# A change to a kernel

A Trainium2 kernel in raw Bass. Each change is traced through the code before it is run; then its result is given, and at the end why.

## The inputs

From the reference program:

~~~python
D_MODEL = 1024
BATCH = 1
SEQ = 512
DEPTH = 2
N_MIXERS = 2
N_POOL_LAYERS = (DEPTH + N_MIXERS - 1) // N_MIXERS
N_MLA_LAYERS = DEPTH // N_MIXERS
EXPAND = 2
POOL_WIDTH = EXPAND * D_MODEL
POOL_WINDOWS = (2, 4, 8, 16)
N_POOL_GROUPS = len(POOL_WINDOWS)
POOL_GROUP = POOL_WIDTH // N_POOL_GROUPS
N_HEADS = 16
QK_NOPE_DIM = 128
QK_ROPE_DIM = 64
QK_HEAD_DIM = QK_NOPE_DIM + QK_ROPE_DIM
V_HEAD_DIM = 128
Q_LORA_RANK = 384
KV_LORA_RANK = 256
MLA_WIDTH = N_HEADS * V_HEAD_DIM
MLA_IN_WIDTH = Q_LORA_RANK + KV_LORA_RANK + QK_ROPE_DIM + MLA_WIDTH
ROPE_THETA = 10000.0
Q_BLOCK = 128
EPS = 1e-6
DEPTH_2 = 1
CHUNK = 64
SGU_CHUNK = 128
HEAD_DIM = 64
D_ATTN = D_MODEL // 2
N_ATTN_HEADS = D_ATTN // HEAD_DIM
D_SGU = D_MODEL // 2
SGU_GROUP_DIM = 64
N_SGU_GROUPS = D_SGU // SGU_GROUP_DIM
D_MIX = D_ATTN + D_SGU
D_IN = 3 * D_ATTN + N_ATTN_HEADS + 2 * D_SGU
D_FF = -(-8 * D_MODEL // (3 * 256)) * 256
_drawn_inputs = setup_inputs
def setup_inputs(seed=0):
    out = dict(first_inputs(seed))
    for name, value in second_inputs(seed + 1).items():
        if name != "x":
            out[name + "_2"] = value
    return out
def setup_inputs(seed=0):
    import zlib
    import numpy as np
    out = dict(_drawn_inputs(seed))
    spreads = {}
    factors = {'pool_norm': 3.101,
     'pool_scale': 4.881,
     'mla_norm': 8.0,
     'mla_q_norm': 8.0,
     'mla_kv_norm': 8.0,
     'sgu_ln_g_2': 5.489,
     'sgu_ln_b_2': 32.084}
    for name, (base, spread) in spreads.items():
        noise = np.random.default_rng([zlib.crc32(name.encode()), seed]).standard_normal(out[name].shape)
        drawn = base * np.exp(spread * noise) if base else spread * noise
        out[name] = __import__('jax').numpy.asarray(drawn.astype(out[name].dtype))
    for name, factor in factors.items():
        out[name] = (out[name] * factor).astype(out[name].dtype)
    return out
~~~

## The kernel

This version passes the check below. Parts that the changes do not touch are left out, as marked.

~~~python
from contextlib import ExitStack
import numpy as np
import concourse.bass as bass
from concourse import mybir
P = 128
S = 512
NB = S // P
D = 1024
DC = D // P
POOL_W = 2048
WINDOWS = (2, 4, 8, 16)
PAD = max(WINDOWS)
PC = POOL_W // P
PG = PC // len(WINDOWS)
HEADS, NOPE, ROPE, VD = 16, 128, 64, 128
HALF = ROPE // 2
# ... lines 17 to 19 left out
GH = P // HALF
GROUPS = HEADS // GH
FOX_HEADS, FOX_D = 8, 64
FOX_PAIRS = FOX_HEADS // 2
D_ATTN = FOX_HEADS * FOX_D
SGU_G, SGU_D = 8, 64
D_SGU = SGU_G * SGU_D
AC = D_ATTN // P
SC = D_SGU // P
SGU_HALF = 64
FF = 2816
FC = FF // P
EPS = 1e-6
MASKED = -1e30
ROW = [P * b * (b + 1) // 2 for b in range(NB + 1)]
COLUMN = [sum(S - P * c for c in range(b)) for b in range(NB + 1)]
SCORE_BANK = (0, 0, 1, 2)
SCORE_AT = (0, P, 0, 0)
TWO_PI = 6.283185307179586
TWO_PI_PARTS = (6.28125, 0.0019340515136718750, 1.2556659146e-06)
# ... lines 40 to 46 stand in the diff
              ("heads", 5 * GROUPS - 1), ("mla_out", PC), ("mix_qk", 9), ("mix_v", 4), ("mix_z", 8),
              ("mix_out", DC), ("ffn_up", 2 * FC), ("ffn_down", FC))
TILE = {name: sum(n for _, n in TILE_SIZES[:i]) for i, (name, _) in enumerate(TILE_SIZES)}
# ... lines 50 to 58 stand in the diff
UNITS = [(kind, g, j) for g in range(GROUPS) for tile in GROUP_TILES for kind, j in tile]
UNIT = {u: i for i, u in enumerate(UNITS)}
UNIT_BANK = [(4 + i) % 8 for i in range(10)] + [6, 7, 5, 6] + [6 + i % 2 for i in range(14, len(UNITS))]
CHUNKS_OF = {"k": KC, "q": QC, "rope": QC}
def unit_place(kind, j):
    for i, tile in enumerate(GROUP_TILES):
        if (kind, j) in tile:
            before = tile[:tile.index((kind, j))]
            return i, 0 if kind == "v" else sum(CHUNKS_OF[k] for k, _ in before)
# ... lines 68 to 70 left out
def sweep(engine, n, tail=0, first=0):
    turn_1, turns = max(1, -(-first // RING)), (n - tail) // RING
    done = min(turn_1 * RING, n)
    for unit in range(first, done):
        yield 0, unit
    if turns > turn_1 + 1:
        with engine.Fori(turn_1, turns) as turn:
            for j in range(RING):
                yield turn, j
        done = turns * RING
    for unit in range(done, n):
        yield 0, unit
def starts(turn, j, n):
    return isinstance(turn, int) and j < n
class NormSemaphores:
    def __init__(self, sem, stage, before, common):
# ... lines 87 to 94 stand in the diff
    def __init__(self, sem, kind):
        self.scores = sem(f"{kind}_scores")
        self.peaks = sem(f"{kind}_peaks")
        self.exped = sem(f"{kind}_exped")
        self.transposed = sem(f"{kind}_transposed")
        self.prob_t_hi = sem(f"{kind}_prob_t_hi")
        self.prob_t_lo = sem(f"{kind}_prob_t_lo")
        self.weighted = sem(f"{kind}_weighted")
        self.out = sem(f"{kind}_out")
def build(nc, x_in, stream, columns, counts_in, positions, rows_in, w_s, spill, out):
    f32, f32r, i32 = mybir.dt.float32, mybir.dt.float32r, mybir.dt.int32
# ... lines 106 to 109 left out
    with ctx:
        def sem(name):
            return ctx.enter_context(nc.semaphore(name))
        def sb(name, shape, dtype=f32):
            return ctx.enter_context(nc.sbuf_tensor(name, shape, dtype))
        def place(kib, name, shape, dtype=f32):
            with ExitStack() as s:
                if kib:
                    s.enter_context(nc.sbuf_tensor(f"below_{name}", [P, int(kib * 256)], f32))
                return s.enter_context(nc.sbuf_tensor(name, shape, dtype))
# ... lines 120 to 124 left out
        cols = sb("cols", [P, N_COLUMNS])
        counts = sb("counts", [P, PAD])
        gain12 = sb("gain12", [P, DC])
        ident = sb("ident", [P, P])
# ... lines 129 to 134 left out
        inv = sb("inv", [P, S])
# ... lines 136 to 141 left out
        b_f = sb("b_f", [P, FOX_HEADS])
# ... lines 143 to 184 left out
        ln_g, ln_b = place(72, "ln_g", [P, D_SGU]), place(74, "ln_b", [P, D_SGU])
# ... lines 186 to 190 left out
        c_parts = place(128, "c_parts", [FOX_HEADS, 4, S], f32r)
        ws_raw, ws_lo = place(141, "ws_raw", [P, SGU_G * P]), place(141, "ws_lo", [P, SGU_G * P], f32r)
        ws_hi = place(76, "ws_hi", [P, SGU_G * P], f32r)
# ... lines 194 to 199 left out
        sgu_hi, sgu_lo = (place(48 + 8 * i, f"sgu_{i}", [P, SC, S], f32r) for i in range(2))
        attn_sq, attn_sqsum = place(64, "attn_sq", [P, FOX_PAIRS, S]), place(72, "attn_sqsum", [P, S])
        attn_inv, mixed = place(74, "attn_inv", [P, S]), place(76, "mixed", [P, 2, S])
        ffn_xg_hi, ffn_xg_lo = (place(104 + 16 * i, f"ffn_xg_{i}", [P, DC, S], f32r) for i in range(2))
# ... lines 204 to 211 stand in the diff
            at = COLUMNS[name] + k
            return cols[:, at:at + 1]
        tile_loaded = [sem(f"tile_loaded_{i}") for i in range(RAW)]
        tile_hi, tile_lo, tile_used = sem("tile_hi"), sem("tile_lo"), sem("tile_used")
        cols_in, small_in, ln_in = sem("cols_in"), sem("small_in"), sem("ln_in")
        patterns, made = sem("patterns"), sem("made")
# ... lines 218 to 224 stand in the diff
        pooled_hi_done, pooled_lo_done = sem("pooled_hi_done"), sem("pooled_lo_done")
        z_silu = sem("z_silu")
        half_tile = sem("half_tile")
        y_ready = sem("y_ready")
        y_hi_done, y_lo_done = sem("y_hi_done"), sem("y_lo_done")
        chunk_done = sem("chunk_done")
# ... lines 231 to 240 left out
        mla, fox = HeadSemaphores(sem, "mla_head"), HeadSemaphores(sem, "fox_head")
# ... lines 242 to 252 left out
        ws_in, ws_cut, ws_hi_done, ws_lo_done = sem("ws_in"), sem("ws_cut"), sem("ws_hi_done"), sem("ws_lo_done")
        sgu_mixed, sgu_gated = sem("sgu_mixed"), sem("sgu_gated")
        branch_squared, branch_prepared, branch_inv_done, branch_scaled = (sem(n) for n in ("branch_squared", "branch_prepared", "branch_inv_done", "branch_scaled"))
        branch_t, sgu_hi_done, sgu_lo_done = sem("branch_t"), sem("sgu_hi_done"), sem("sgu_lo_done")
# ... lines 257 to 263 stand in the diff
        def ends_tile(u):
            return GROUP_TILES[unit_place(u[0], u[2])[0]][-1] == (u[0], u[2])
        def wait_unit(engine, u):
            if ends_tile(u):
                engine.wait_ge(tile_used, unit_tile(u) + 1)
            else:
# ... lines 270 to 282 stand in the diff
            sp.dma_start(raw[:, 0, :], stream[0]).then_inc(tile_loaded[0], 16)
            for i in range(4):
                sp.dma_start(x[:, 2 * i:2 * i + 2, :], x_in[:, 2 * i:2 * i + 2, :]).then_inc(x_loaded[i], 16)
            sp.dma_start(raw[:, 1, :], stream[1]).then_inc(tile_loaded[1], 16)
            def load(turn, j):
                if not starts(turn, j, RAW):
                    sp.wait_ge(tile_lo, turn * RING + (j - RAW + 1))
                    sp.dma_start(raw[:, j % RAW, :], stream[turn * RING + j]).then_inc(tile_loaded[j % RAW], 16)
            def rope_rows(g, part, halves):
                if part == 0:
                    sp.wait_ge(turned_hi_done, 2 * g + 2)
                else:
                    sp.wait_ge(turned_lo_done, 2 * g + 2)
                for i in halves:
                    source, at = (turned_hi, turned_lo)[part], HALF * (2 * part + i)
                    for h in range(GH):
                        sp.dma_start(plain(rope_q[at:at + HALF, g % 2, h, :]),
                                     plain(source[HALF * h:HALF * h + HALF, i, :])).then_inc(rope_q_in, 16)
            for turn, j in sweep(sp, TILE["heads"]):
                load(turn, j)
            for i in range(5 * GROUPS):
                load(0, TILE["heads"] + i)
                if i < 4:
                    rope_rows(0, i // 2, (i % 2,))
                elif i >= 8 and (i - 3) % 5 < 2:
# ... lines 308 to 316 stand in the diff
            pool.memset(mask[:], 0.0).then_inc(patterns, 1)
            pool.memset(upper[:], 1.0).then_inc(patterns, 1)
            pool.wait_ge(patterns, 3)
            pool.affine_select(out=ident[:], in_=ident[:], compare_op=ALU.not_equal, fill=1.0, base=0,
# ... lines 321 to 330 left out
            low_tiles(TILE["mla_out"] + RING)
# ... lines 332 to 335 left out
            for step, blocks in enumerate(((0, 1), (2, 3), (0, 1), (2, 3))):
# ... lines 337 to 340 left out
                for b in blocks:
                    if step < 2:
                        pool.wait_ge(ln_centred, b + 1)
                        if b == 0:
                            pool.wait_ge(ln_in, 32)
                        pool.tensor_tensor(zv[:, b, :], zv[:, b, :], ln_g[:], ALU.mult).then_inc(ln_gained, 1)
                        pool.wait_ge(ln_gained, b + 1)
                        pool.tensor_tensor(zv[:, b, :], zv[:, b, :], ln_b[:], ALU.add).then_inc(zvn_ready, 1)
                    else:
# ... lines 350 to 359 stand in the diff
            def settle(instruction):
                own[0] += 1
                instruction.then_inc(asteps, 1)
                act.wait_ge(asteps, own[0])
            def split_tile(stage, turn, j):
                t = TILE[stage] + j + AHEAD
# ... lines 366 to 368 left out
                if not starts(turn, t, RING):
                    act.wait_ge(tile_used, turn * RING + (t - RING + 1))
                act.activation(w_hi[:, t % RING, :], raw[:, t % RAW, :], ACT.Copy).then_inc(tile_hi, 1)
            def norm_in_chunk(n, k, xg, sq, sqsum, gain):
                act.wait_ge(n.x_ready, k + 1)
                act.activation(xg[:, k, :], x[:, k, :], ACT.Copy, scale=gain(k)).then_inc(n.xg_hi, 1)
                if k >= 3:
                    act.wait_ge(n.summed, k - 2)
                act.activation(sq[:, k % 2, :] if k else sqsum[:], x[:, k, :], ACT.Square).then_inc(n.squared, 1)
            def norm_root(n):
                act.wait_ge(n.prepared, n.before + 1)
                act.activation(inv[:], mean_sq[:], ACT.Sqrt).then_inc(n.inv, 1)
            act.dma_start(cols[:], columns).then_inc(cols_in, 16)
            act.dma_start(counts[:], counts_in).then_inc(small_in, 16)
            act.dma_start(b_f[:], rows_in[:, 0:FOX_HEADS]).then_inc(small_in, 16)
# ... lines 384 to 386 left out
            for k in range(DC):
                act.wait_ge(x_loaded[k // 2], 16)
                act.activation(pool_xg_hi[:, k, :], x[:, k, :], ACT.Copy, scale=col("pool_norm", k)).then_inc(n.xg_hi, 1)
            split_tile("pool_u", 0, -2)
            for k in range(DC):
                if k >= 3:
                    act.wait_ge(n.summed, k - 2)
                act.activation(pool_sq[:, k % 2, :] if k else pool_sqsum[:], x[:, k, :], ACT.Square).then_inc(n.squared, 1)
                if k == 3:
                    split_tile("pool_u", 0, -1)
            for n in range(PC):
# ... lines 398 to 400 left out
                else:
                    act.wait_ge(pooled_ready, n)
                    act.activation(pooled_hi[:, n - 1, :], pooled[:, (n - 1) % 2, :], ACT.Copy).then_inc(pooled_hi_done, 1)
            for n in range(PC):
# ... lines 405 to 409 left out
                if n == 0:
                    act.wait_ge(pooled_ready, PC)
                    act.dma_start(pos_i[:], positions).then_inc(pos_in, 16)
                    act.activation(pooled_hi[:, PC - 1, :], pooled[:, (PC - 1) % 2, :], ACT.Copy).then_inc(pooled_hi_done, 1)
# ... lines 414 to 418 left out
            def y_high(k, before=0):
                act.wait_ge(mla.out if before else y_ready, k + 1)
                act.activation(y_hi[:, k, :], z[:, k, :], ACT.Copy).then_inc(y_hi_done, 1)
# ... lines 422 to 435 left out
            def unit_high(u):
                kind, g, j = u
                if u == ("k", 0, 0):
                    act.wait_ge(x_spilled, 16)
                target = {"k": k_hi, "q": q_hi, "v": v_hi}[kind]
                wait_unit(act, u)
                act.activation(target[:, j, :], bank[UNIT_BANK[UNIT[u]]][:], ACT.Copy).then_inc(unit_hi, 1)
            def prepare_tile(g, i):
                for n, (kind, k) in enumerate(GROUP_TILES[i]):
                    if kind != "rope":
                        unit_high((kind, g, k))
                    if n == 0:
                        t = group_tile(g, i)
                        stage = "mla_in" if t < TILE["heads"] else "heads"
# ... lines 450 to 453 left out
            def turn_split(g):
# ... lines 455 to 457 left out
                for i, t in enumerate((turned_1, turned_2)):
                    act.activation(turned_hi[:, i, :], t[:], ACT.Copy).then_inc(turned_hi_done, 1)
            act.dma_start(spill, x[:]).then_inc(x_spilled, 16)
            for u in range(LC + 1 + PC):
# ... lines 462 to 466 left out
                if 1 <= u <= LC:
                    act.wait_ge(mla_evac, u)
                    act.activation(lat_sq[:, u - 1, :], lat[:, u - 1, :], ACT.Square).then_inc(lat_squared, 1)
                if u == LC + 1:
                    for i in range(2):
                        act.wait_ge(lat_prepared, i + 1)
                        act.activation(lat_sqsum[:, i, :], lat_sqsum[:, i, :], ACT.Sqrt).then_inc(lat_inv, 1)
                    act.wait_ge(rope_k_summed, 1)
                    act.activation(rope_k_hi[:], bank[5][:], ACT.Copy).then_inc(rope_k_hi_done, 1)
                if u == LC + 3:
                    for i in range(LC):
                        act.wait_ge(lat_ready, i + 1)
                        act.activation(lat_hi[:, i, :], lat[:, i, :], ACT.Copy).then_inc(lat_hi_done, 1)
# ... lines 480 to 487 left out
            def exps(s, h, target, scale):
                for b in range(NB):
# ... lines 490 to 493 left out
                    act.activation(target[:, ROW[b]:ROW[b + 1]], bank[SCORE_BANK[b]][:, SCORE_AT[b]:SCORE_AT[b] + n],
                                   ACT.Exp, bias=neg_peak[:, h % 2, b:b + 1], scale=scale,
                                   accum_out=row_sum[:, h % 2, b:b + 1]).then_inc(s.exped, 1)
            def normalise_last(h, target, before=0):
                b = NB - 1
                act.wait_ge(sum_inverted, before + h + 1)
                act.activation(target[:, ROW[b]:ROW[b + 1]], target[:, ROW[b]:ROW[b + 1]], ACT.Copy,
                               scale=inv_sum[:, h % 2, b:b + 1]).then_inc(probs, 1)
            def transposed_high(s, h, target):
                if h:
                    act.wait_ge(s.weighted, h)
                for b in range(NB):
                    act.wait_ge(s.transposed, NB * h + b + 1)
                    act.activation(target[:, COLUMN[b]:COLUMN[b + 1]], bank[3 + b % 2][:, 0:S - P * b],
                                   ACT.Copy).then_inc(s.prob_t_hi, 1)
# ... lines 509 to 524 left out
                    split_tile("mla_out", 0, 0)
                for k in {12: range(0, 4), 13: range(4, 8), 14: (8, 9), 15: range(10, 14)}.get(h, ()):
                    y_high(k, PC)
            act.wait_ge(mla.weighted, HEADS)
# ... lines 529 to 531 left out
            n = norm["mix"]
            def mix_norm_chunk(k):
                act.wait_ge(n.x_ready, k + 1)
                act.activation(mix_xg_hi[:, k, :], x[:, k, :], ACT.Copy, scale=gain12[:, k:k + 1]).then_inc(n.xg_hi, 1)
                if k >= 3:
                    act.wait_ge(n.summed, 2 * (k - 2))
                act.activation(mix_sq[:, k % 2, 0, :] if k else mix_sqsum[:, 0, :], x[:, k, :], ACT.Square).then_inc(n.squared, 1)
                act.activation(mix_sq[:, k % 2, 1, :] if k else mix_sqsum[:, 1, :], x[:, k, :], ACT.Square,
# ... lines 540 to 546 stand in the diff
                split_tile("mix_qk", 0, u)
                if u == 0:
                    act.wait_ge(n.prepared, n.before + 1)
                    act.activation(inv_1[:], mean_sq[:], ACT.Sqrt).then_inc(n.inv, 1)
                    act.wait_ge(n.prepared, n.before + 2)
                    act.activation(inv[:], mean_sq[:], ACT.Sqrt).then_inc(n.inv, 1)
                elif u != 5:
                    m = u if u < 5 else u - 1
                    act.wait_ge(qk_ready, m)
                    target = fq_hi if m <= 4 else fk_hi
                    act.activation(target[:, (m - 1) % 4, :], qk_t[:, (m - 1) % 2, :], ACT.Copy).then_inc(qk_hi, 1)
# ... lines 558 to 563 left out
            act.activation(fk_hi[:, 3, :], qk_t[:, 1, :], ACT.Copy).then_inc(qk_hi, 1)
            act.wait_ge(c_summed, 1)
            act.activation(c_parts[:, 0, :], bank[6][0:FOX_HEADS, :], ACT.Copy).then_inc(c_hi_done, 1)
# ... lines 567 to 576 left out
            act.activation(ws_hi[:], ws_raw[:], ACT.Copy).then_inc(ws_hi_done, 1)
            split_tile("mix_v", 0, 3)
            act.wait_ge(inv_t_ready, 1)
            for b in range(NB):
                if b == NB - 1:
                    act.wait_ge(tile_used, TILE["mix_z"])
                else:
                    act.wait_ge(v_summed, b + 1)
                act.activation(fv_hi[:, b, :], bank[b][:], ACT.Copy, scale=inv_t[:, b:b + 1]).then_inc(fv_hi_done, 1)
            def sgu_evacuate(c):
                act.wait_ge(tile_used, TILE["mix_z"] + 2 * c + 2)
                half = slice(D_SGU // 2 * (c % 2), D_SGU // 2 * (c % 2 + 1))
                for b in range(NB):
                    at = D_SGU // 2 * (b % 2)
                    act.activation((zv, zu)[c // 2][:, b, half], bank[6 + b // 2][:, at:at + D_SGU // 2], ACT.Copy,
                                   scale=inv_t[:, b:b + 1]).then_inc(z_evac, 1)
# ... lines 593 to 595 left out
            def attn_high(pair):
                act.wait_ge(fox.out, 2 * pair + 2)
                act.activation(attn_hi[:, pair, :], attn[:, pair, :], ACT.Copy, scale=col("out_norm", pair)).then_inc(attn_hi_done, 1)
            def norms_high(blocks):
                for b in blocks:
                    act.wait_ge(zvn_ready, b + 1)
                    act.activation(zvn_hi[:, b, :], zv[:, b, :], ACT.Copy).then_inc(zvn_hi_done, 1)
# ... lines 603 to 607 left out
            for h in range(FOX_HEADS):
# ... lines 609 to 618 left out
                if h == 3:
                    act.wait_ge(decay_in, 8 * 16)
                    act.wait_ge(ln_prepared, 1)
                    act.activation(rstd[:], rstd[:], ACT.Sqrt).then_inc(ln_rstd, 1)
# ... lines 623 to 630 left out
            for pair in range(FOX_PAIRS):
                act.activation(attn_sq[:, pair, :], attn[:, pair, :], ACT.Square).then_inc(attn_squared, 1)
            act.wait_ge(sgu_gated, SGU_G)
            for b in range(NB):
                if b:
                    act.wait_ge(branch_squared, b)
                act.activation(junk[:], zu[:, b, :], ACT.Square, accum_out=branch_sq[:, b:b + 1]).then_inc(branch_squared, 1)
            act.wait_ge(branch_prepared, 1)
            act.activation(branch_inv[:], branch_inv[:], ACT.Sqrt).then_inc(branch_inv_done, 1)
            act.wait_ge(attn_prepared, 1)
            act.activation(attn_inv[:], attn_inv[:], ACT.Sqrt).then_inc(attn_inv_done, 1)
            for c in range(SC):
# ... lines 643 to 648 stand in the diff
                for c in ((), (), (), (), (0, 1, 2, 3), (4,), (5,), (6, 7))[k]:
                    norm_in_chunk(n, c, ffn_xg_hi, ffn_sq, ffn_sqsum, lambda c: col("ffn_norm", c))
            def act_high(turn, n):
                index = turn * 2 + n
                act.wait_ge(act_ready, index + 1)
                act.activation(act_hi[:, index, :], up[:, n % 2, :], ACT.Copy).then_inc(act_hi_done, 1)
            for turn, j in sweep(act, 2 * FC):
                split_tile("ffn_up", turn, j)
                if starts(turn, j, 1):
                    norm_root(norm["ffn"])
                if j % 2 == 0:
                    act.wait_ge(ffn_evac, turn * RING + (j + 1))
                    act.activation(gated[:, j // 2 % 2, :], gated[:, j // 2 % 2, :], ACT.Silu).then_inc(gate_silu, 1)
# ... lines 662 to 687 stand in the diff
            own = [0]
            def settle(instruction):
                own[0] += 1
                instruction.then_inc(steps, 1)
                dve.wait_ge(steps, own[0])
            def low_chunk(n, k, xg_hi, xg_lo, gain):
                dve.wait_ge(n.xg_hi, k + 1)
                dve.scalar_tensor_tensor(xg_lo[:, k, :], x[:, k, :], gain(k), plain(xg_hi[:, k, :]),
                                         ALU.mult, ALU.subtract).then_inc(n.xg_lo, 1)
            def sum_chunk(n, k, pairs):
                if k:
                    dve.wait_ge(n.squared, len(pairs) * (k + 1))
                    if k >= 2:
                        dve.wait_ge(n.summed, len(pairs) * (k - 1))
                    for total, square in pairs:
                        dve.tensor_tensor(total, total, square(k), ALU.add).then_inc(n.summed, 1)
            def norm_chunk(n, k, xg_hi, xg_lo, gain, pairs):
                low_chunk(n, k, xg_hi, xg_lo, gain)
                sum_chunk(n, k, pairs)
            def norm_mean(n, b, source_scale=1.0 / D):
                dve.wait_ge(n.mean, n.before + 1)
# ... lines 709 to 720 stand in the diff
                for k in range(DC + 1):
                    if k < DC:
                        take_bank(stage, n, k)
                    if k:
                        norm_chunk(n, k - 1, xg_hi, xg_lo, gain, [(sqsum[:], lambda c: sq[:, c % 2, :])])
            def rope_angles(i):
                if i == 0:
                    dve.wait_ge(pos_in, 16)
                    settle(dve.tensor_copy(angle[:], pos_i[:]))
                    settle(dve.tensor_scalar(angle[:], angle[:], col("inv_freq"), None, ALU.mult))
                settle(dve.tensor_scalar(turns_of[:], angle[:], 1.0 / TWO_PI, (0.0, 0.25)[i], ALU.mult, ALU.add))
                settle(dve.tensor_scalar(turns_of[:], turns_of[:], ROUNDER, None, ALU.add))
# ... lines 733 to 743 left out
            dve.tensor_copy(ident_r[:], ident[:]).then_inc(made, 1)
            dve.tensor_copy(mask_r[:], mask[:]).then_inc(made, 1)
            for i in range(2):
                dve.tensor_tensor(fold[:, ROPE * i:ROPE * (i + 1)], ident[:, 0:ROPE], ident[:, ROPE:P], ALU.add).then_inc(made, 1)
# ... lines 748 to 755 left out
            dve.tensor_tensor(gain12[:], cols[:, COLUMNS["final_norm"]:COLUMNS["final_norm"] + DC],
                              cols[:, COLUMNS["mix_norm"]:COLUMNS["mix_norm"] + DC], ALU.mult).then_inc(made, 1)
            for i in range(2):
                settle(dve.memset(u_pad[:, i, 0:PAD], 0.0))
            dve.wait_ge(n.inv, n.before + 1)
# ... lines 761 to 764 left out
            for c in range(PC):
                window = WINDOWS[c // PG]
                u = u_pad[:, c % 2, :]
                dve.wait_ge(tile_used, TILE["pool_u"] + c + 1)
                dve.tensor_tensor(u[:, PAD:], bank[c % 4][:], inv[:], ALU.mult).then_inc(in_evac, 1)
                dve.wait_ge(in_evac, c + 1)
                total, reach, spare = u, 1, (sum_a, sum_b)
                while reach < window:
                    target = spare[0]
# ... lines 774 to 785 left out
            for c in range(PC):
                dve.wait_ge(tile_used, TILE["pool_z"] + c + 1)
                dve.tensor_tensor(z[:, c, :], bank[c % 4][:], inv[:], ALU.mult).then_inc(in_evac, 1)
# ... lines 789 to 795 left out
            for c in range(PC):
                if c % 2:
                    dve.wait_ge(tile_used, TILE["pool_group"] + c // 2 + 1)
# ... lines 799 to 809 left out
            def unit_low(u):
                kind, g, j = u
# ... lines 812 to 851 left out
                    dve.scalar_tensor_tensor(rope_a[ROPE:P, :], bank[u % 4][ROPE:P, :], col("rope_sign")[ROPE:P, :],
                                             sin[ROPE:P, :], ALU.mult, ALU.mult).then_inc(mla_evac, 1)
# ... lines 854 to 1016 left out
            for h in range(FOX_HEADS):
# ... lines 1018 to 1025 left out
                rows = slice(FOX_D * (h % 2), FOX_D * (h % 2 + 1))
                dve.tensor_copy(attn[rows, h // 2, :], bank[5][rows, :]).then_inc(fox.out, 1)
                if h == 3:
# ... lines 1029 to 1036 left out
                    dve.reciprocal(rstd[:], rstd[:]).then_inc(ln_prepared, 1)
# ... lines 1038 to 1054 left out
            dve.reciprocal(branch_inv[:], branch_inv[:]).then_inc(branch_prepared, 1)
# ... lines 1056 to 1060 left out
            dve.reciprocal(attn_inv[:], attn_inv[:]).then_inc(attn_prepared, 1)
# ... lines 1062 to 1067 left out
            for k in range(DC + 1):
                if k < DC:
                    dve.wait_ge(tile_used, TILE["mix_out"] + k + 1)
# ... lines 1071 to 1073 left out
                    dve.tensor_tensor(x[:, k, :], t, x[:, k, :], ALU.add).then_inc(n.x_ready, 1)
# ... lines 1075 to 1078 left out
            dve.wait_ge(norm["ffn"].inv, norm["ffn"].before + 1)
            def act_low(turn, n):
                index = turn * 2 + n
                dve.wait_ge(act_hi_done, index + 1)
                dve.tensor_tensor(act_lo[:, index, :], up[:, n % 2, :], plain(act_hi[:, index, :]), ALU.subtract).then_inc(act_lo_done, 1)
            for turn, j in sweep(dve, 2 * FC):
                dve.wait_ge(tile_used, turn * RING + (TILE["ffn_up"] + j + 1))
                n = j // 2
                if j % 2 == 0:
                    dve.tensor_tensor(gated[:, n % 2, :], bank[j % 4][:], inv[:], ALU.mult).then_inc(ffn_evac, 1)
                    if not starts(turn, j, 4):
                        act_low(turn, n - 2)
                else:
                    if not starts(turn, j, 4):
                        dve.wait_ge(act_lo_done, turn * 2 + (n - 1))
                    dve.tensor_tensor(up[:, n % 2, :], bank[j % 4][:], inv[:], ALU.mult).then_inc(ffn_evac, 1)
                    dve.wait_ge(ffn_evac, turn * RING + (j + 1))
                    dve.wait_ge(gate_silu, turn * 2 + (n + 1))
# ... lines 1097 to 1114 stand in the diff
                pe.matmul(target, a_hi, b_hi, start=start, stop=False)
                pe.matmul(target, a_hi, b_lo, start=False, stop=False)
                return pe.matmul(target, a_lo, b_hi, start=False, stop=stop)
            def wblock(t, i, width=P):
                return w_hi[:, t % RING, width * i:width * (i + 1)], w_lo[:, t % RING, width * i:width * (i + 1)]
            def wait_tile(turn, t):
                pe.wait_ge(tile_lo, turn * RING + (t + 1))
            def projection(stage, turn, j, b, xg_hi, xg_lo, xg_lo_done=None):
                t = TILE[stage] + j
# ... lines 1124 to 1128 left out
                last.then_inc(tile_used, 1)
            def mean(sem_in, value, total, b, sem_out):
                pe.wait_ge(sem_in, value)
                pe.matmul(b[:], ones[:], total, start=True, stop=True).then_inc(sem_out, 1)
            def out_product(stage, before):
                for turn, j in sweep(pe, PC, tail=PC):
                    t = TILE[stage] + j
                    wait_tile(turn, t)
                    for i in range(8):
                        k = 8 * (j % 2) + i
                        if j < 2:
                            pe.wait_ge(y_lo_done, before + k + 1)
                        last = three(bank[(j // 2 + 4) % 8][:], *wblock(t, i), y_hi[:, k, :], y_lo[:, k, :], k == 0, k == PC - 1)
                    last.then_inc(tile_used, 1)
# ... lines 1143 to 1153 left out
            for i in range(PC * PG // 8):
# ... lines 1155 to 1158 left out
                for half in range(2):
# ... lines 1160 to 1167 left out
                    last.then_inc(tile_used if half else half_tile, 1)
            out_product("pool_out", 0)
            def unit(u):
                kind, g, j = u
                i = UNIT[u]
                before = [n for n in range(i) if UNIT_BANK[n] == UNIT_BANK[i]]
                if before:
                    pe.wait_ge(unit_evac, before[-1] + 1)
# ... lines 1176 to 1190 left out
                last.then_inc(tile_used if ends_tile(u) else unit_done, 1)
# ... lines 1192 to 1215 left out
            def scores_mla(h, blocks):
# ... lines 1217 to 1220 left out
                for b in blocks:
# ... lines 1222 to 1224 left out
                    target = bank[i][:, at:at + n]
# ... lines 1226 to 1336 left out
            def scores_fox(h, banks):
                pair, half = divmod(h, 2)
                rows = slice(FOX_D * half, FOX_D * (half + 1))
                r = 32 * (h % 4)
                for i in banks:
# ... lines 1342 to 1344 left out
                    for b in blocks:
                        n = P * (b + 1)
                        target = bank[i][:, SCORE_AT[b]:SCORE_AT[b] + n]
# ... lines 1348 to 1384 left out
            for first in (0, 4):
                for n in range(first, first + 4):
                    t = TILE["mix_out"] + n
                    wait_tile(0, t)
                    if first:
                        pe.wait_ge(norm["ffn"].x_ready, n - 3)
# ... lines 1391 to 1406 left out
                for n in range(first, first + 4):
                    t = TILE["mix_out"] + n
                    for k in range(SC):
                        if n == 0:
                            pe.wait_ge(sgu_lo_done, k + 1)
                        last = three(bank[4 + n % 4][:], *wblock(t, AC + k), sgu_hi[:, k, :], sgu_lo[:, k, :], k == 0, k == SC - 1)
                    last.then_inc(tile_used, 1)
            n = norm["ffn"]
            for turn, j in sweep(pe, 2 * FC):
                if starts(turn, j, 4):
                    pe.wait_ge(n.x_ready, j + 5)
                else:
                    pe.wait_ge(ffn_evac, turn * RING + (j - 3))
# ... lines 1420 to 1439 stand in the diff
           final_norm_g_2):
    import concourse.bacc as bacc
    from concourse.bass_utils import run_bass_kernel_spmd
    (x, positions, pool_norm, pool_w_in, pool_w_group, pool_scale, pool_w_out, mla_norm, mla_w_in, mla_q_norm,
     mla_w_q_b, mla_kv_norm, mla_w_kv_b, mla_w_out, mix_norm, w_in, b_f, ln_g, ln_b, w_s, b_s, out_norm, w_out,
     ffn_norm, w_gate_up, w_down) = (
        np.asarray(a)[0] for a in (
            x, positions, pool_norm, pool_w_in, pool_w_group, pool_scale, pool_w_out, mla_norm, mla_w_in,
            mla_q_norm, mla_w_q_b, mla_kv_norm, mla_w_kv_b, mla_w_out, mix_norm_g_2, w_in_2, b_f_2, sgu_ln_g_2,
            sgu_ln_b_2, w_s_2, b_s_2, out_norm_g_2, w_out_2, ffn_norm_g_2, w_gate_up_2, w_down_2))
    final_norm, final_norm_2 = np.asarray(final_norm), np.asarray(final_norm_g_2)
    stream = np.zeros((N_TILES, P, 8 * P), np.float32)
    def put(tile, at, part):
        stream[tile, :, at:at + part.shape[1]] = part
    def rows(w, k):
        return w[P * k:P * (k + 1)]
    def outputs(tile, w, at=0):
        for k in range(w.shape[0] // P):
            put(tile, at + P * k, rows(w, k))
    for n in range(2 * PC):
        outputs(TILE["pool_u"] + n, pool_w_in[:, P * n:P * (n + 1)])
# ... lines 1461 to 1467 stand in the diff
                i = chunks * n + k
                put(TILE[name] + i // 8, P * (i % 8), rows(w, k)[:, P * n:P * (n + 1)])
    t = TILE["mla_in"]
# ... lines 1471 to 1474 left out
    outputs(t + LC, np.concatenate([half_1, half_2, half_2, half_1], axis=1))
# ... lines 1476 to 1478 left out
    w_q = mla_w_q_b.reshape(QC * P, HEADS, NOPE + ROPE)
    w_kv = mla_w_kv_b.reshape(KC * P, HEADS, NOPE + VD)
    for g in range(GROUPS):
# ... lines 1482 to 1490 left out
        for k in range(KC):
            put(group_tile(g, GH), S * k, rows(w_v, k))
# ... lines 1493 to 1495 left out
    for k in range(DC):
        put(TILE["mix_qk"] + 4, P * k, rows(w_in, k)[:, gates:gates + FOX_HEADS])
        put(TILE["mix_v"] + k // 2, S * (k % 2), rows(w_in, k)[:, 2 * D_ATTN:gates])
    quarter = D_SGU // 2
    for c in range(4):
        at = gates + FOX_HEADS + (D_SGU if c < 2 else 0) + quarter * (c % 2)
        for k in range(DC):
# ... lines 1503 to 1508 stand in the diff
    def as_columns(v):
        return v.reshape(-1, P).T
    inv_freq = (1.0 / (10000.0 ** (np.arange(0, ROPE, 2, dtype=np.float32) / np.float32(ROPE)))).astype(np.float32)
# ... lines 1512 to 1520 stand in the diff
        "columns": columns,
        "counts_in": counts,
        "positions_in": np.tile(positions, (P, 1)),
        "lines": lines,
        "w_s": w_s.transpose(2, 0, 1).reshape(P, SGU_G * P),
    }
    arrays = {k: np.ascontiguousarray(v) for k, v in arrays.items()}
# ... lines 1528 to 1534 stand in the diff
~~~

## The check

Each version is built for the chip and then run in the instruction-level simulator with its race detector on. The run must end, and the outputs must be finite and agree with the reference within bounds. A version can fail by a data race, a semaphore race, a deadlock, NaN or inf, wrong values, a read of memory that it has not written, or a refusal by the build. The simulator fills memory that was never written with NaN and refuses most reads of bytes that still belong to an earlier tile.

## Change 1, to the kernel above

~~~diff
--- before.py
+++ after.py
@@ -40,7 +40,7 @@
 ROUNDER = 12582912.0
 COLUMN_SIZES = (("pool_norm", DC), ("pool_scale", PC), ("mla_norm", DC), ("q_norm", QC), ("kv_norm", KC),
                 ("final_norm", DC), ("mix_norm", DC), ("out_norm", DC), ("ffn_norm", DC),
-                ("final_norm_2", DC), ("b_s", SGU_G), ("inv_freq", 1), ("rope_sign", 1))
+                ("b_s", SGU_G), ("inv_freq", 1), ("rope_sign", 1))
 COLUMNS = {name: sum(n for _, n in COLUMN_SIZES[:i]) for i, (name, _) in enumerate(COLUMN_SIZES)}
 N_COLUMNS = sum(n for _, n in COLUMN_SIZES)
 TILE_SIZES = (("pool_u", PC), ("pool_z", PC), ("pool_group", PC * PG // 8), ("pool_out", PC), ("mla_in", LC + 1 + PC + 1),
@@ -50,9 +50,7 @@
 N_TILES = sum(n for _, n in TILE_SIZES)
 RING = 4
 RAW = 2
-POOL_OUT_CHUNKS = (0, 1)
-DVE_OUT_CHUNKS = tuple(range(2, DC))
-OUT_ORDER = (2, 3, 0, 4, 5, 1, 6, 7)
+HALF_D = D // 2
 AHEAD = RING - 1
 GROUP_TILES = ((("k", 0), ("rope", 0), ("rope", 1)), (("k", 1), ("q", 0), ("q", 1)), (("k", 2), ("q", 2)),
                (("k", 3), ("q", 3)), tuple(("v", b) for b in range(NB)))
@@ -87,8 +85,8 @@
         self.before = before
         self.mean, self.prepared, self.inv = common
         self.x_ready = sem(f"{stage}_x_ready") if stage != "pool" else None
-        self.xg_hi = sem(f"{stage}_xg_hi") if stage != "final" else None
-        self.xg_lo = sem(f"{stage}_xg_lo") if stage != "final" else None
+        self.xg_hi = sem(f"{stage}_xg_hi")
+        self.xg_lo = sem(f"{stage}_xg_lo")
         self.squared = sem(f"{stage}_squared")
         self.summed = sem(f"{stage}_summed")
 class HeadSemaphores:
@@ -204,8 +202,9 @@
         ffn_sq, ffn_sqsum = place(136, "ffn_sq", [P, 2, S]), place(140, "ffn_sqsum", [P, S])
         act_hi, act_lo = (place(16 + 44 * i, f"act_{i}", [P, FC, S], f32r) for i in range(2))
         gated, up = place(142, "gated", [P, 2, S]), place(146, "up", [P, 2, S])
-        fin_sq, fin_sqsum = place(104, "fin_sq", [P, 2, S]), place(108, "fin_sqsum", [P, S])
-        x_gained = place(110, "x_gained", [P, DC, S])
+        fin_junk, gain_row = place(104, "fin_junk", [P, S]), place(150, "gain_row", [P, D])
+        y_out = place(106, "y_out", [P, NB, D])
+        fin_sq, fin_inv = place(154, "fin_sq", [P, NB, 2]), place(154.125, "fin_inv", [P, NB])
         bank = [ctx.enter_context(nc.psum_tensor(f"bank{b}", [P, S], f32)) for b in range(8)]
         MEAN_BANK = 7
         def col(name, k=0):
@@ -218,7 +217,7 @@
         x_loaded = [sem(f"x_loaded_{i}") for i in range(4)]
         common = sem("norm_mean"), sem("norm_prepared"), sem("norm_inv")
         norm = {n: NormSemaphores(sem, n, before, common)
-                for n, before in (("pool", 0), ("mla", 1), ("mix", 2), ("ffn", 4), ("final", 5))}
+                for n, before in (("pool", 0), ("mla", 1), ("mix", 2), ("ffn", 4))}
         steps = sem("dve_steps")
         asteps = sem("act_steps")
         in_evac, pooled_ready = sem("in_evac"), sem("pooled_ready")
@@ -257,7 +256,8 @@
         attn_hi_done, attn_lo_done = sem("attn_hi_done"), sem("attn_lo_done")
         attn_squared, attn_summed, attn_mean, attn_prepared, attn_inv_done = (sem(n) for n in ("attn_squared", "attn_summed", "attn_mean", "attn_prepared", "attn_inv_done"))
         ffn_evac, gate_silu, act_ready, act_hi_done, act_lo_done = (sem(n) for n in ("ffn_evac", "gate_silu", "act_ready", "act_hi_done", "act_lo_done"))
-        gained, pool_out_ready = sem("gained"), sem("pool_out_ready")
+        gain_in, block_done, fin_squared = sem("gain_in"), sem("block_done"), sem("fin_squared")
+        fin_summed, fin_prepared, fin_root = sem("fin_summed"), sem("fin_prepared"), sem("fin_root")
         out_ready, stored = sem("out_ready"), sem("stored")
         def unit_tile(u):
             return group_tile(u[1], unit_place(u[0], u[2])[0])
@@ -270,13 +270,11 @@
                 engine.wait_ge(unit_done, sum(not ends_tile(o) for o in UNITS[:UNIT[u] + 1]))
         def hi_units(u):
             return sum(o[0] != "rope" for o in UNITS[:UNIT[u] + 1])
-        def store(engine, k):
-            if k in POOL_OUT_CHUNKS:
-                engine.wait_ge(pool_out_ready, POOL_OUT_CHUNKS.index(k) + 1)
-                engine.dma_start(out[:, k, :], x_gained[:, k, :]).then_inc(stored, 16)
-            else:
-                engine.wait_ge(out_ready, DVE_OUT_CHUNKS.index(k) + 1)
-                engine.dma_start(out[:, k, :], x[:, k, :]).then_inc(stored, 16)
+        def store(engine, i):
+            b, half = divmod(i, 2)
+            c = slice(HALF_D * half, HALF_D * (half + 1))
+            engine.wait_ge(out_ready, i + 1)
+            engine.dma_start(out[:, b, c], y_out[:, b, c]).then_inc(stored, 16)
         block = ctx.enter_context(nc.Block())
         @block.sync
         def _(sp):
@@ -308,9 +306,9 @@
                     rope_rows((i - 3) // 5, (i - 3) % 5, (0, 1))
             for turn, j in sweep(sp, N_TILES, first=TILE["heads"] + 5 * GROUPS):
                 load(turn, j)
-            for k in OUT_ORDER[1::2]:
-                store(sp, k)
-            sp.wait_ge(stored, 16 * DC)
+            for i in range(1, 2 * NB, 2):
+                store(sp, i)
+            sp.wait_ge(stored, 16 * 2 * NB)
         @block.gpsimd
         def _(pool):
             pool.memset(ident[:], 0.0).then_inc(patterns, 1)
@@ -350,10 +348,6 @@
                         pool.wait_ge(zvn_hi_done, b + 1)
                         pool.tensor_tensor(zvn_lo[:, b, :], zv[:, b, :], plain(zvn_hi[:, b, :]), ALU.subtract).then_inc(zvn_lo_done, 1)
             low_tiles(N_TILES, first=first)
-            pool.wait_ge(norm["final"].inv, norm["final"].before + 1)
-            for k in POOL_OUT_CHUNKS:
-                pool.wait_ge(gained, k + 1)
-                pool.tensor_tensor(x_gained[:, k, :], x_gained[:, k, :], inv[:], ALU.mult).then_inc(pool_out_ready, 1)
         @block.scalar
         def _(act):
             own = [0]
@@ -540,7 +534,7 @@
                                scale=col("final_norm", k)).then_inc(n.squared, 1)
             out_stage("mla_out", mix_norm_chunk, first=1)
             act.dma_start(ln_g[:], rows_in[:, FOX_HEADS:FOX_HEADS + D_SGU]).then_inc(ln_in, 16)
-            act.dma_start(ln_b[:], rows_in[:, FOX_HEADS + D_SGU:]).then_inc(ln_in, 16)
+            act.dma_start(ln_b[:], rows_in[:, FOX_HEADS + D_SGU:FOX_HEADS + 2 * D_SGU]).then_inc(ln_in, 16)
             act.wait_ge(n.summed, 2 * (DC - 1))
             act.dma_start(ws_raw[:], w_s).then_inc(ws_in, 16)
             for u in range(9):
@@ -643,6 +637,7 @@
                 act.wait_ge(branch_t, c + 1)
                 act.activation(sgu_hi[:, c, :], bank[6 + c % 2][:], ACT.Copy, scale=col("out_norm", AC + c)).then_inc(sgu_hi_done, 1)
             n = norm["ffn"]
+            act.dma_start(gain_row[:], rows_in[:, FOX_HEADS + 2 * D_SGU:]).then_inc(gain_in, 16)
             for k in range(DC):
                 if k:
                     split_tile("mix_out", 0, k)
@@ -662,26 +657,28 @@
                 elif not starts(turn, j, 2):
                     act_high(turn, j // 2 - 1)
             act_high(0, FC - 1)
-            n = norm["final"]
-            def final_chunk(k):
-                act.wait_ge(n.x_ready, k + 1)
-                if k in POOL_OUT_CHUNKS:
-                    act.activation(x_gained[:, k, :], x[:, k, :], ACT.Copy, scale=col("final_norm_2", k)).then_inc(gained, 1)
-                if k >= 3:
-                    act.wait_ge(n.summed, k - 2)
-                act.activation(fin_sq[:, k % 2, :] if k else fin_sqsum[:], x[:, k, :], ACT.Square).then_inc(n.squared, 1)
-            done = 0
             for k in range(FC):
                 split_tile("ffn_down", 0, k)
-                if done < DC and FC * (done + 1) <= 8 * (k - 1):
-                    final_chunk(done)
-                    done += 1
-            for k in range(done, DC):
-                final_chunk(k)
-            norm_root(n)
-            for k in OUT_ORDER[::2]:
-                store(act, k)
-            act.wait_ge(stored, 16 * DC)
+            act.wait_ge(chunk_done, 1)
+            act.activation(fin_junk[:, 0:1], cols[:, 0:1], ACT.Sqrt, scale=0.0).then_inc(fin_root, 1)
+            act.wait_ge(fin_root, 1)
+            def final_root(b):
+                act.wait_ge(fin_prepared, b + 1)
+                act.activation(fin_inv[:, b:b + 1], fin_inv[:, b:b + 1], ACT.Sqrt, scale=float(D)).then_inc(fin_root, 1)
+            for b in range(NB):
+                for half in range(2):
+                    i = 2 * b + half
+                    act.wait_ge(block_done, i + 1)
+                    if i:
+                        act.wait_ge(fin_squared, i)
+                    act.activation(fin_junk[:], bank[(4 + i) % 8][:], ACT.Square,
+                                   accum_out=fin_sq[:, b, half:half + 1]).then_inc(fin_squared, 1)
+                    if b and half == 0:
+                        final_root(b - 1)
+                        store(act, 2 * b - 2)
+            final_root(NB - 1)
+            store(act, 2 * NB - 2)
+            act.wait_ge(stored, 16 * 2 * NB)
             act.wait_ge(x_spilled, 16)
         @block.vector
         def _(dve):
@@ -709,12 +706,7 @@
                 settle(dve.tensor_scalar(mean_sq[:], b[:], source_scale, EPS, ALU.mult, ALU.add))
                 dve.reciprocal(mean_sq[:], mean_sq[:]).then_inc(n.prepared, 1)
             def take_bank(stage, n, k):
-                if stage != "ffn_down":
-                    dve.wait_ge(tile_used, TILE[stage] + 2 * (k + 1))
-                elif FC * (k + 1) % 8 == 0:
-                    dve.wait_ge(tile_used, TILE[stage] + FC * (k + 1) // 8)
-                else:
-                    dve.wait_ge(chunk_done, sum(FC * (c + 1) % 8 != 0 for c in range(k + 1)))
+                dve.wait_ge(tile_used, TILE[stage] + 2 * (k + 1))
                 dve.tensor_tensor(x[:, k, :], bank[(k + 4) % 8][:], x[:, k, :], ALU.add).then_inc(n.x_ready, 1)
             def residual(stage, name, xg_hi, xg_lo, sq, sqsum, gain):
                 n = norm[name]
@@ -1097,18 +1089,22 @@
                     dve.tensor_tensor(up[:, n % 2, :], up[:, n % 2, :], gated[:, n % 2, :], ALU.mult).then_inc(act_ready, 1)
             act_low(0, FC - 2)
             act_low(0, FC - 1)
-            n = norm["final"]
-            for k in range(DC):
-                take_bank("ffn_down", n, k)
-                if k:
-                    dve.wait_ge(n.squared, k + 1)
-                    if k >= 2:
-                        dve.wait_ge(n.summed, k - 1)
-                    dve.tensor_tensor(fin_sqsum[:], fin_sqsum[:], fin_sq[:, k % 2, :], ALU.add).then_inc(n.summed, 1)
-            norm_mean(n, bank[0])
-            dve.wait_ge(n.inv, n.before + 1)
-            for k in DVE_OUT_CHUNKS:
-                dve.scalar_tensor_tensor(x[:, k, :], x[:, k, :], col("final_norm_2", k), inv[:], ALU.mult, ALU.mult).then_inc(out_ready, 1)
+            dve.wait_ge(gain_in, 16)
+            def final_block(b):
+                dve.wait_ge(fin_root, b + 2)
+                for half in range(2):
+                    c = slice(HALF_D * half, HALF_D * (half + 1))
+                    dve.scalar_tensor_tensor(y_out[:, b, c], bank[(4 + 2 * b + half) % 8][:], fin_inv[:, b:b + 1], gain_row[:, c],
+                                             ALU.mult, ALU.mult).then_inc(out_ready, 1)
+            for b in range(NB):
+                dve.wait_ge(fin_squared, 2 * b + 2)
+                dve.tensor_scalar(fin_inv[:, b:b + 1], fin_sq[:, b, 0:1], fin_sq[:, b, 1:2], D * EPS, ALU.add,
+                                  ALU.add).then_inc(fin_summed, 1)
+                dve.wait_ge(fin_summed, b + 1)
+                dve.reciprocal(fin_inv[:, b:b + 1], fin_inv[:, b:b + 1]).then_inc(fin_prepared, 1)
+                if b:
+                    final_block(b - 1)
+            final_block(NB - 1)
         @block.tensor
         def _(pe):
             def three(target, a_hi, a_lo, b_hi, b_lo, start, stop):
@@ -1420,20 +1416,28 @@
                 projection("ffn_up", turn, j, bank[j % 4], ffn_xg_hi, ffn_xg_lo, n.xg_lo if starts(turn, j, 1) else None)
                 if starts(turn, j, 1):
                     mean(n.summed, DC - 1, ffn_sqsum[:], bank[MEAN_BANK], n.mean)
-            for n in range(DC):
-                for k in range(FC):
-                    block_n = FC * n + k
-                    t = TILE["ffn_down"] + block_n // 8
-                    if block_n % 8 == 0:
-                        wait_tile(0, t)
-                    if n == 0:
-                        pe.wait_ge(act_lo_done, k + 1)
-                    last = three(bank[(n + 4) % 8][:], *wblock(t, block_n % 8), act_hi[:, k, :], act_lo[:, k, :], k == 0, k == FC - 1)
-                    if block_n % 8 == 7:
-                        last.then_inc(tile_used, 1)
-                    elif k == FC - 1:
-                        last.then_inc(chunk_done, 1)
-            mean(norm["final"].summed, DC - 1, fin_sqsum[:], bank[0], norm["final"].mean)
+            for k in range(FC):
+                t = TILE["ffn_down"] + k
+                wait_tile(0, t)
+                pe.wait_ge(act_lo_done, k + 1)
+                for b in range(NB):
+                    a = slice(P * b, P * (b + 1))
+                    for half in range(2):
+                        i = 2 * b + half
+                        target = bank[(4 + i) % 8]
+                        if k == 0:
+                            if i >= 4:
+                                pe.wait_ge(ffn_evac, 2 * FC - 8 + i + 1)
+                            for c in range(4):
+                                last = pe.matmul(target[:, P * c:P * (c + 1)], x[:, 4 * half + c, a], ident[:], start=c == 0, stop=False,
+                                                 is_transpose=True)
+                            if i == 0:
+                                last.then_inc(chunk_done, 1)
+                        last = three(target[:], act_hi[:, k, a], act_lo[:, k, a], *wblock(t, half, HALF_D), False, k == FC - 1)
+                        if k == FC - 1:
+                            last.then_inc(block_done, 1)
+                if k < FC - 1:
+                    last.then_inc(tile_used, 1)
 def kernel(x, positions, pool_norm, pool_w_in, pool_w_group, pool_scale, pool_w_out, mla_norm, mla_w_in,
            mla_q_norm, mla_w_q_b, mla_kv_norm, mla_w_kv_b, mla_w_out, final_norm, mix_norm_g_2, w_in_2, b_f_2,
            sgu_ln_g_2, sgu_ln_b_2, w_s_2, b_s_2, out_norm_g_2, w_out_2, ffn_norm_g_2, w_gate_up_2, w_down_2,
@@ -1461,7 +1465,7 @@
     for c in range(PC):
         g, n = divmod(c, PG)
         outputs(TILE["pool_group"] + c // 2, pool_w_group[g][:, P * n:P * (n + 1)], PG * P * (c % 2))
-    for name, w in (("pool_out", pool_w_out), ("mla_out", mla_w_out), ("ffn_down", w_down)):
+    for name, w in (("pool_out", pool_w_out), ("mla_out", mla_w_out)):
         chunks = w.shape[0] // P
         for n in range(DC):
             for k in range(chunks):
@@ -1503,6 +1507,8 @@
             put(TILE["mix_z"] + 2 * c + k // 4, quarter * (k % 4), rows(w_in, k)[:, at:at + quarter])
     for n in range(DC):
         outputs(TILE["mix_out"] + n, w_out[:, P * n:P * (n + 1)])
+    for k in range(FC):
+        put(TILE["ffn_down"] + k, 0, rows(w_down, k))
     for n in range(FC):
         outputs(TILE["ffn_up"] + 2 * n, w_gate_up[:, P * n:P * (n + 1)])
         outputs(TILE["ffn_up"] + 2 * n + 1, w_gate_up[:, FF + P * n:FF + P * (n + 1)])
@@ -1512,9 +1518,9 @@
     sign = np.repeat(np.array([-1, 1, -1, 1], np.float32), HALF)
     columns = np.concatenate([as_columns(v) for v in (
         pool_norm, pool_scale, mla_norm, mla_q_norm, mla_kv_norm, final_norm, mix_norm, out_norm, ffn_norm,
-        final_norm_2, b_s, np.tile(inv_freq, GH), sign)], axis=1)
+        b_s, np.tile(inv_freq, GH), sign)], axis=1)
     counts = np.tile((1.0 / np.arange(1, PAD + 1)).astype(np.float32), (P, 1))
-    lines = np.tile(np.concatenate([b_f, ln_g, ln_b]), (P, 1))
+    lines = np.tile(np.concatenate([b_f, ln_g, ln_b, final_norm_2]), (P, 1))
     arrays = {
         "x_in": x.T.reshape(DC, P, S).transpose(1, 0, 2),
         "stream": stream,
@@ -1528,7 +1534,7 @@
     nc = bacc.Bacc("TRN2", target_bir_lowering=False, num_devices=1)
     args = [nc.dram_tensor(k, v.shape, mybir.dt.from_np(v.dtype), kind="ExternalInput").ap() for k, v in arrays.items()]
     spill = nc.dram_tensor("spill", (P, DC, S), mybir.dt.float32, kind="Internal").ap()
-    out = nc.dram_tensor("out", (P, DC, S), mybir.dt.float32, kind="ExternalOutput").ap()
+    out = nc.dram_tensor("out", (P, NB, D), mybir.dt.float32, kind="ExternalOutput").ap()
     build(nc, *args, spill, out)
     r = run_bass_kernel_spmd(nc, [arrays], core_ids=[0])
-    return r.results[0]["out"].transpose(1, 0, 2).reshape(D, S).T.reshape(1, S, D)
+    return r.results[0]["out"].transpose(1, 0, 2).reshape(1, S, D)
~~~

### Trace

1. Hunks, in diff order.
 - Columns table: `final_norm_2` leaves; N_COLUMNS falls by 8. `HALF_D` = 512 replaces the output order tuples.
 - NormSemaphores: the "final" special case goes.
 - Buffers: `fin_sq`, `fin_sqsum`, `x_gained` are replaced by `fin_junk` (104 KiB), `gain_row` (150), `y_out` (106), `fin_sq` (154), `fin_inv` (154.125).
 - Semaphores: `gained`, `pool_out_ready` go; `gain_in`, `block_done`, `fin_squared`, `fin_summed`, `fin_prepared`, `fin_root` come.
 - `store(engine, i)` writes half blocks of `y_out`; sync stores odd i, scalar even i; `stored` reaches 128.
 - gpsimd tail removed. The `ln_b` DMA is given an end; `gain_row` DMA added on scalar.
 - Scalar tail: squares with row sums, roots, stores.
 - Vector tail: sum, reciprocal, `final_block`.
 - Tensor tail: transposes of x seed eight banks, then products with down weights as the moving operand.
 - Host: `w_down` layout, `lines`, output shape.

2. Host layout. `put(TILE["ffn_down"] + k, 0, rows(w_down, k))` places a [128, 1024] slab in a 1024-wide tile, FC = 22 tiles, equal to the entry `("ffn_down", FC)`. `wblock(t, half, HALF_D)` takes columns 0:512 or 512:1024. The product of `act_hi[:, k, a]` (K=128, M=128) with it gives [sequence, 512 outputs]. `lines` has width 8+512+512+1024 = 2056; `ln_b` reads 520:1032 and `gain_row` reads 1032:2056, 1024 wide. The shapes agree, and output [P, NB, D] transposed to (NB, P, D) gives row 128b+p.

3. Does the seed survive the accumulation? For k=0, c=0 the transpose has start=True and clears the bank's bits; c=1..3 write columns 128..511 with start=False, whose bits are clear, so they overwrite. By the Trainium skill's PSUM page, an fp32 transpose does set the bits on its outputs, so the products with start=False add to x. Each bank holds only its own group. The values come out as x plus the down projection.

4. Bank reuse. i=0..3 uses banks 4..7, whose mix_out contents were read before x_ready reached 8; PE waited for `x_ready` j+5 = 8 at j=3. Bank 7 also held the mean, read by vector before it could issue any ffn_evac. For i=4, `ffn_evac` must reach 44-8+5 = 41, which is the reading of j=40 in bank 0; i=7 needs 44, j=43 in bank 3. These waits cover the reads.

5. `fin_junk` and `y_out` lie on the old ffn_xg bytes. Scalar first waits `chunk_done` 1, which comes from the last transpose of i=0, after all ffn_up matmuls in PE order. Matmuls complete in program order by the Trainium skill's TensorE page, so the readers are done. Vector's `y_out` writes come later still, behind fin_root. `gain_row` at 150..154 lies above `up` (146..150); the earlier tenants of those bytes, if any, are in left-out lines. The base space is left out as well, so no sum can be formed.

6. Arithmetic. Sum of squares plus D*EPS, reciprocal, then Sqrt with scale 1024: sqrt(1024/(sum+1024 eps)) = 1/sqrt(mean+eps). The dummy Sqrt makes fin_root 1, so block b's root makes it b+2, matching vector's `fin_root, b + 2`. The one-column operands are fp32 SBUF and legal on both engines. The numbers line up.

7. Now the handshake between scalar and vector, run by hand. Scalar, b=0: block_done 1, Square i=0, fin_squared 1; then i=1, fin_squared 2. No root and no store, since `if b and half == 0` is false. Vector, b=0: waits fin_squared 2, sums, reciprocal, fin_prepared 1; `if b` is false, so `final_block(0)` is not issued yet.

8. Scalar, b=1, half=0, i=2: block_done 3, fin_squared wait 2 met, Square, fin_squared 3. Then `final_root(0)`: fin_prepared 1 is met, fin_root 2. Then `store(act, 2 * b - 2)` = store(act, 0), which does `engine.wait_ge(out_ready, i + 1)`, i.e. out_ready 1, on the scalar queue. The next Square, i=3, stands behind that wait.

9. Who raises out_ready to 1? Only `final_block(0)` on vector. Vector's b=1 trip begins with `dve.wait_ge(fin_squared, 2 * b + 2)` = 4, and `final_block(b - 1)` stands after it. fin_squared is 3; the fourth increment is Square i=3. Is there another source? `fin_squared` appears only on that Square; `out_ready` only in `final_block`. Could sync help? It waits out_ready 2 itself in store(sp, 1). So scalar waits for out_ready ≥ 1, held by vector, and vector waits for fin_squared ≥ 4, held by scalar. The cycle closes with no dependence on timing.

10. Is the store perhaps reached only after both halves? The lines `final_root(b - 1)` and `store(act, 2 * b - 2)` are both inside the `half == 0` branch, before the half=1 Square. Both waits are queue waits on in-order engines, so nothing passes them.

11. Remaining places. The tensor engine does not depend on these two and completes its block_done increments (8). Tiles: `tile_used` is skipped for the last k only, and no later tile needs it. The removed gpsimd tail has no remaining consumer.

12. Weighing: data flow, bank reuse and arithmetic hold in the printed lines. Space and the old tenants of 150..154 KiB are unresolved but unsupported as faults. The circular wait between out_ready 1 and fin_squared 4 is met on every schedule at the second block. The forecast is a hang in the output tail, with scalar, vector and sync all stopped.

Verdict before the run: it deadlocks (chance of passing: 3 in 100).

### Result

The version deadlocked.

~~~text
DeadlockException: Deadlock detected!
simulate(): machine quiescent with 17 timeline(s) still parked — deadlock:
  core 0 I-10038: parked on SemWait { wait: SyncWait { sync_type: semaphore, id: 97, ant_name: Some("barrier_Pool_Activation_PE_DVE_SP_release"), wait_mode: sem_ge_imm, wait_value: Some(1), wait_reg: None }, receive_overhead_ns: 12 }
  core 0 I-10044: parked on SemWait { wait: SyncWait { sync_type: semaphore, id: 96, ant_name: Some("barrier_Pool_Activation_PE_DVE_SP_gather"), wait_mode: sem_ge_imm, wait_value: Some(4), wait_reg: None }, receive_overhead_ns: 8 }
  core 0 I-2084: parked on SemWait { wait: SyncWait { sync_type: semaphore, id: 252, ant_name: Some("out_ready"), wait_mode: sem_ge_imm, wait_value: Some(1), wait_reg: None }, receive_overhead_ns: 4 }
  core 0 I-269: parked on SemWait { wait: SyncWait { sync_type: semaphore, id: 252, ant_name: Some("out_ready"), wait_mode: sem_ge_imm, wait_value: Some(2), wait_reg: None }, receive_overhead_ns: 0 }
  core 0 I-4039: parked on SemWait { wait: SyncWait { sync_type: semaphore, id: 248, ant_name: Some("fin_squared"), wait_mode: sem_ge_imm, wait_value: Some(4), wait_reg: None }, receive_overhead_ns: 7 }
[cut]
~~~

## Trying a fix

Steps 7 to 10 found it: I-2084 is scalar at `out_ready` 1, I-4039 vector at `fin_squared` 4, I-269 sync at `out_ready` 2. The message is cut. The repair must issue both Squares of block b before `store(act, 2 * b - 2)`; moving that store suffices.

~~~diff
--- before.py
+++ after.py
@@ -676,5 +676,6 @@
                     if b and half == 0:
                         final_root(b - 1)
-                        store(act, 2 * b - 2)
+                if b:
+                    store(act, 2 * b - 2)
             final_root(NB - 1)
             store(act, 2 * NB - 2)
~~~

At block b scalar now raises fin_squared to 2b+2 before it waits for out_ready 2b-1. Vector then reaches final_block(b-1), whose fin_root wait of b+1 is met by final_root(b-1). All eight stores remain, so stored still ends at 128. No count or buffer changes. The remaining risk is a fault that the hang hid: the earlier tenants of 150 to 154 KiB, or the seeded accumulation. Chance of passing: 86 in 100.

The patched version passed the check.

The pass confirms that the output tail ends with correct values and that the hang hid no second fault in the simulator; the patched version was not run on a chip. The patch cures the cycle and gives up only issuing store 2b-2 before block b's second Square. "The repair must issue both Squares" is too strong: moving `final_block(b - 1)` ahead of vector's `fin_squared` wait would also break it.

## Why change 1 failed

The code alone decides this: a wait on an in-order queue holds everything behind it, so the engine that raises the awaited semaphore must need none of what stands there before it raises it. Before the change, `store(act, k)` stood after the last Square and `norm_root(n)`, so no compute waited behind a store. A chip would hang too: the Trainium skill's page on debugging hangs names unsatisfiable semaphore waits as a cause of hangs (not run).

The trace in hindsight. The trace's forecast was right. Steps 7 to 9 decided it, and they hold: they give the two opposed waits before the run. Step 10 rightly rules out that the store comes after both halves, and step 12's three stopped engines match the parked waits. Step 5 left the earlier tenants of 150 to 154 KiB and the base space open because those lines are left out. The build went through and the run reached the second block, so the buffers fit. The failing run never read `gain_row`; the patched version leaves its placement unchanged, and its pass shows no fault there in the simulator. The patched version keeps the seeding of step 3, the bank waits of step 4 and the arithmetic of step 6, so its pass supports them in the simulator only.

To carry over. When a change puts a wait, such as a store's, ahead of other work on an engine's queue, list what stands behind that wait, and check that the engine raising the awaited semaphore needs none of it first, directly or through another engine. In a loop, start with the first trip on which the wait is issued.
